# A change to a kernel

A Trainium2 kernel in Tile for eight cores. Each change is traced through the code before it is run; then its result is given, and at the end why.

## The inputs

From the reference program:

~~~python
D_MODEL = 1024
BATCH = 1
SEQ = 512
DEPTH = 2
N_BRANCH = 4
HEAD_DIM = 64
BRANCH_WIDTH = D_MODEL // N_BRANCH
N_HEADS = BRANCH_WIDTH // HEAD_DIM
NORM_EPS = 1e-6
RW_DECAY_LORA = 64
RW_AAA_LORA = 64
RW_GATE_LORA = 128
RW_DECAY_SCALE = 0.606531
RW_LN_EPS = 64e-5
SB_BLOCK = 128
RET_CHUNK = 128
RET_GN_EPS = 1e-5
ROPE_BASE = 10000.0
CONV_WIDTH = 31
CONV_LN_EPS = 1e-5
D_FF = 2816
N_EXPERTS = 8
TOP_K = 2
D_FF_EXPERT = 1408
MOE_BLOCK = 256
RW_IN = 3 * BRANCH_WIDTH + RW_DECAY_LORA + RW_AAA_LORA + RW_GATE_LORA
SB_IN = 3 * BRANCH_WIDTH
RET_IN = 4 * BRANCH_WIDTH
CONV_IN = 2 * BRANCH_WIDTH
N_IN = RW_IN + SB_IN + RET_IN + CONV_IN
MIX_SPLITS = [RW_IN, RW_IN + SB_IN, RW_IN + SB_IN + RET_IN]
RW_SPLITS = [BRANCH_WIDTH, 2 * BRANCH_WIDTH, 3 * BRANCH_WIDTH,
             3 * BRANCH_WIDTH + RW_DECAY_LORA, 3 * BRANCH_WIDTH + RW_DECAY_LORA + RW_AAA_LORA]
kernel_name = "hybrid_rwkv7_stickbreak_retnet_conformer_moe"
~~~

The reference program's inputs, by name, type and shape, before any split over the cores:

~~~text
x: bfloat16 [1, 512, 1024]
norm_mix: bfloat16 [2, 1024]
w_in: bfloat16 [2, 1024, 3328]
rw_mu: bfloat16 [2, 1024]
rw_w0: bfloat16 [2, 256]
rw_w2: bfloat16 [2, 64, 256]
rw_a0: bfloat16 [2, 256]
rw_a2: bfloat16 [2, 64, 256]
rw_g2: bfloat16 [2, 128, 256]
rw_k_k: bfloat16 [2, 256]
rw_k_a: bfloat16 [2, 256]
rw_r_k: bfloat16 [2, 4, 64]
rw_ln_w: bfloat16 [2, 256]
rw_ln_b: bfloat16 [2, 256]
sb_q_norm: bfloat16 [2, 64]
sb_k_norm: bfloat16 [2, 64]
ret_gn: bfloat16 [2, 256]
conv_dw: bfloat16 [2, 31, 256]
conv_b: bfloat16 [2, 256]
conv_ln_w: bfloat16 [2, 256]
conv_ln_b: bfloat16 [2, 256]
w_gate: bfloat16 [2, 4, 1024, 1024]
w_branch: bfloat16 [2, 4, 256, 1024]
w_out: bfloat16 [2, 1024, 1024]
norm_ffn: bfloat16 [2, 1024]
ffn_w1: bfloat16 [1, 1024, 2816]
ffn_w3: bfloat16 [1, 1024, 2816]
ffn_w2: bfloat16 [1, 2816, 1024]
router: bfloat16 [1, 1024, 8]
moe_w1: bfloat16 [1, 8, 1024, 1408]
moe_w3: bfloat16 [1, 8, 1024, 1408]
moe_w2: bfloat16 [1, 8, 1408, 1024]
~~~

## The kernel

This version passes the check below. Parts that the changes do not touch are left out, as marked.

~~~python
from contextlib import nullcontext
import numpy as np
import ml_dtypes
from concourse import mybir
import concourse.bass as bass
BF = mybir.dt.bfloat16
F32 = mybir.dt.float32
AF = mybir.ActivationFunctionType
OP = mybir.AluOpType
ALL = ("core_a", "core_b", "hbm")
GROUPS = [list(range(8))]
S = 512
D = 1024
# ... lines 14 to 25 left out
def _consts():
# ... lines 27 to 37 left out
    ms = [bd(16) * gt, (bd(32) - bd(16)) * gt, (bd(64) - bd(32)) * gt, (1 - bd(64)) * gt]
# ... lines 39 to 50 left out
    own = [np.concatenate([blk * 128 + b * 64 + np.arange(64) for blk in range(4)]) for b in range(2)]
# ... lines 52 to 55 left out
    for r in range(8):
# ... lines 57 to 63 left out
        kk = np.arange(S)
        m0 = kk[None, :256] >= o[:128, None]
        m1 = kk[None, :] >= o[128:, None]
        sb.append(np.concatenate([m0, m1], 1) * -30000.0)
# ... lines 68 to 83 left out
def kernel(tc, ins, outs):
    nc = tc.nc
    V, A, G, T = nc.vector, nc.scalar, nc.gpsimd, nc.tensor
    pid = nc.sync.partition_id()
    pidv = nc.vector.partition_id()
    h64 = (pid // 2) * 64
    pidg = nc.gpsimd.partition_id()
    h64g = (pidg // 2) * 64
# ... lines 92 to 97 stand in the diff
            tc.sbuf_pool(name="fil", bufs=1) as F, tc.psum_pool(name="ps", bufs=3) as PS, \
            tc.psum_pool(name="psr", bufs=4) as PR, \
            tc.psum_pool(name="psg", bufs=1) as PG:
        def ps(shape=(128, 512), dt=F32, tag="po"):
            return (PR if tag == "pr" else PS).tile(list(shape), dt, name="bank_" + tag, tag=tag)
        def pr(shape=(128, 512), dt=F32):
            return ps(shape, dt, "pr")
        gate_to = [None]
        def wload(out, in_):
            d = nc.sync.dma_start(out=out, in_=in_)
            if gate_to[0]:
                tc.add_manual_dep(d.ins, gate_to[0], mybir.DependencyInfo(mybir.DependencyClass.Sync, mybir.DependencyReason.DATA),
                                  reason="after the exchange")
        def load(pool, name, shape, dt, src, tag=None):
            t_ = pool.tile(list(shape), dt, name=name, tag=tag or name, bufs=2 if tag == "wi" else 1)
            wload(t_[:], src)
            return t_
        def cload(name, dt, per_core=False):
            src = cd[name]
            shp = list(src.shape)
            if per_core:
                a = src[bass.ds(pid, 1)]
                return load(CP, "c_" + name, shp[1:], dt, a.rearrange("o p f -> (o p) f"))
            return load(CP, "c_" + name, shp, dt, src[:])
        xt = P.tile([128, 4, D], BF, name="xt", tag="big0")
# ... lines 123 to 125 left out
        identb = cload("ident", BF)
        pcol = {}
        nmb = CP.tile([128, 8], BF, name="nmb")
        nc.sync.dma_start(out=nmb[:], in_=ins["norm_mix"][0].rearrange("(j p) -> p j", p=128))
        for nm in ("norm_mix", "norm_ffn"):
            pcol[nm] = CP.tile([128, 2, 8], F32, name="pf_" + nm)
        V.tensor_copy(pcol["norm_mix"][:, 0], nmb[:])
# ... lines 133 to 136 left out
        onesb = CP.tile([128, 128], BF, name="onesb")
# ... lines 138 to 141 left out
        def load_win_a(l):
            src = w_in[l].rearrange("(j p) c -> p j c", p=128)
            wi = WP.tile([128, 8, 1152], BF, name="wi", tag="wi", bufs=2)
# ... lines 145 to 150 left out
        def load_win_b(l, wi, copy):
            src = w_in[l].rearrange("(j p) c -> p j c", p=128)
# ... lines 153 to 163 left out
        def load_merge(l):
            wg = WP.tile([128, 4, 8, 128], BF, name="wg")
            for i in range(4):
                wload(wg[:, i], ins["w_gate"][l, i].rearrange("(j p) c -> p j c", p=128))
            wb = WP.tile([128, 4, 4, 128], BF, name="wb")
            for i, base in ((0, 0), (1, 64), (2, 0), (3, 64)):
                wload(wb[base:base + 64, i], ins["w_branch"][l, i].rearrange("(h p) c -> p h c", p=64))
            wo = WP.tile([128, 8, 128], BF, name="wo")
            wload(wo[:], ins["w_out"][l].rearrange("(j p) c -> p j c", p=128))
            return wg, wb, wo
        def col(name, src, n, dyn=None, dup=False):
# ... lines 175 to 179 left out
        def mu_half(dst, off, n, dyn=True):
            mu = ins["rw_mu"]
            src = mu[:, bass.ds(h64g + off, n)] if dyn else mu[:, off:off + n]
            nc.gpsimd.dma_start(out=dst, in_=src.rearrange("l c -> c l"))
        def taps(l):
            for s in range(4):
                st = (30 - s) % 4
                n = 8 if s < 3 else 7
                src = ins["conv_dw"][l][st:31:4, bass.ds(pidg * 32, 32)]
# ... lines 189 to 209 left out
        def load_params_b():
# ... lines 211 to 217 left out
            pcol["dw"] = dwf
# ... lines 219 to 223 left out
        def load_params_c():
# ... lines 225 to 227 left out
            for nm in ("conv_ln_w", "conv_ln_b"):
# ... lines 229 to 231 left out
                pcol[nm] = f_
        def load_params_d():
            for nm in ("conv_ln_w", "conv_ln_b"):
                G.tensor_scalar(pcol[nm][0:64], pcol[nm][0:64], 0.5, None, op0=OP.mult)
        def load_params_e():
            full("norm_ffn", 0)
            full("norm_mix", 1)
            full("norm_ffn", 1)
            taps(1)
        def load_lora(l):
            w2 = WP.tile([128, 64], BF, name="rw2")
            a2 = WP.tile([128, 64], BF, name="ra2")
            g2 = WP.tile([128, 64], BF, name="rg2")
            wload(w2[0:64], ins["rw_w2"][l][:, bass.ds(h64, 64)])
# ... lines 246 to 262 stand in the diff
            hi = pool.tile([128, n], BF, name=nm + "h")
            lo = pool.tile([128, n], BF, name=nm + "l")
            pows[nm] = G.tensor_tensor(r[:], src, nhalf[:, 0:n], op=OP.pow).ins
            V.tensor_copy(hi[:], r[:])
            V.tensor_tensor(lo[:], r[:], hi[:], op=OP.subtract)
            return hi, lo
        def bcast(out, parts, i0, n, m):
            for i in range(n):
# ... lines 271 to 277 stand in the diff
            return ring("rf" if dt == F32 else "rb", name, [p, n], dt)
        xown = P.tile([128, S], F32, name="xown")
        hTp = P.tile([128, 8, S + 2], BF, name="hTp")
        V.memset(hTp[:, :, 0:2], 0.0)
        hT = hTp[:, :, 2:S + 2]
        zero1 = CP.tile([128, 1], F32, name="zero1")
        V.memset(zero1[:], 0.0)
        def first_norm():
            ss = P.tile([128, 4], F32, name="ss0")
            rs = P.tile([128, 4], F32, name="rs0")
            junk = P.tile([128, D], BF, name="junk", tag="big1")
            junk2 = P.tile([128, D], BF, name="junk2", tag="hid")
            for b in range(4):
                if b % 2:
                    V.scalar_tensor_tensor(junk2[:], xt[:, b], 1.0, xt[:, b], op0=OP.mult, op1=OP.mult, accum_out=ss[:, b:b + 1])
                else:
                    A.activation(junk[:], xt[:, b], AF.Square, accum_out=ss[:, b:b + 1])
            V.tensor_scalar(rs[:], ss[:], 1.0 / D, 1e-6, op0=OP.mult, op1=OP.add)
            pw = G.tensor_tensor(rs[:], rs[:], nhalf[:, 0:4], op=OP.pow)
            dg = F.tile([128, 4, 128], BF, name="dg0", tag="b1", bufs=RB["b1"])
            for b in range(4):
                V.tensor_scalar(dg[:, b], identb[:], rs[:, b:b + 1], None, op0=OP.mult)
            for j in range(8):
                p_ = pr() if j % 2 else ps()
                for b in range(4):
                    T.matmul(p_[:, 128 * b:128 * b + 128], lhsT=xt[:, b, 128 * j:128 * j + 128], rhs=dg[:, b], start=True, stop=True)
                if j % 2:
                    A.activation(hT[:, j], p_[:], AF.Copy, scale=pcol["norm_mix"][:, 0, j:j + 1])
# ... lines 306 to 312 stand in the diff
            V.tensor_copy(xown[:], p_[:])
# ... lines 314 to 345 stand in the diff
                mv = pool.tile([128, 2, 2], F32, name=nm + "mv")
                rs = pool.tile([128, 2], F32, name=nm + "rs")
                for c in range(2):
                    with tc.issue_after(after[0]) if after else nullcontext():
                        V.bn_stats(st[:, c], src[:, c])
# ... lines 351 to 353 left out
                with tc.issue_after(after[1]) if after else nullcontext():
                    pows[nm] = G.tensor_tensor(rs[:], rs[:], nhalf[:, 0:2], op=OP.pow).ins
                for c in range(2):
                    V.tensor_scalar(yn[:, c], src[:, c], mv[:, c, 0:1], rs[:, c:c + 1], op0=OP.subtract, op1=OP.mult)
                pT = bank((128, 256), BF)
                for c in range(2):
                    T.transpose(pT[0:64, 128 * c:128 * c + 128], yn[:, c], identb[:])
# ... lines 361 to 369 stand in the diff
                    T.matmul(p_[0:m], lhsT=wi[:, j, c0:c0 + m], rhs=hT[:, j], start=(j == 0), stop=(j == 7))
                return p_
            def projq(c0):
                p_ = ps()
                for j in range(8):
                    T.matmul(p_[:, 0:256].rearrange("p (k i) -> p k i", k=4), lhsT=wi[:, j, c0:c0 + 128],
                             rhs=hT[:, j].rearrange("p (k i) -> p k i", k=4)[:, :, bass.ds(o64, 64)], start=(j == 0), stop=(j == 7))
                return p_
            def shifted(p_, n, idx, o):
                e = t256("sh", p=128)
                A.activation(e[0:n], p_[0:n, 2:258], AF.Copy, scale=pcol["omu"][0:n, idx, l:l + 1])
                V.scalar_tensor_tensor(o[0:n], p_[0:n, 1:257], pcol["mu"][0:n, idx, l:l + 1], e[0:n], op0=OP.mult, op1=OP.add)
                return o
            sbx = P.tile([128, 2048], F32, name="sbx", tag="big0")
            mtx = P.tile([128, 4096], BF, name="mtx", tag="big2")
# ... lines 385 to 388 left out
            rk = shifted(projh(0), 128, 0, t256("rk", p=128))
            wa = shifted(projh(256), 128, 2, t256("wa", p=128))
            r_ = rk[0:64]
            k_ = rk[64:128]
            kk0 = t256("kk0")
            V.tensor_scalar(kk0[:], k_, pcol["rw_k_k"][64:128, l:l + 1], None, op0=OP.mult)
            ksq0 = t256("ksq0")
            A.activation(ksq0[:], k_, AF.Square, scale=pcol["rw_k_k"][64:128, l:l + 1])
            tw = t256("tw", BF)
            A.activation(tw[0:64], wa[0:64], AF.Tanh)
            tw2 = t256("tw2", BF)
            V.tensor_copy(tw2[:], wa[64:128])
            pvv, pgg = projh(128, 64), projh(384)
            pn1 = pr((128, 8))
            for c in range(2):
                T.matmul(pn1[:, c:c + 1], lhsT=ksq0[:, 128 * c:128 * c + 128], rhs=onesf[0:64, 0:1], start=True, stop=True)
            ss1 = R.tile([128, 2], F32, name="ss1")
            V.tensor_scalar(ss1[:], pn1[:, 0:2], 1e-24, None, op0=OP.max)
            vv = shifted(pvv, 64, 1, R.tile([64, 256], BF, name="vv"))
            vb = vv[:]
            gg = shifted(pgg, 128, 3, t256("gg", p=128))
# ... lines 410 to 415 stand in the diff
            lw = t256("lw")
            A.activation(lw[:], pz[0:64, 0:256], AF.Tanh, scale=0.5, bias=pc("rw_w0"))
            ta = t256("ta")
            A.activation(ta[:], pz[0:64, 256:512], AF.Tanh, scale=0.5, bias=pc("rw_a0"))
            V.tensor_scalar(lw[:], lw[:], -0.5 * 0.606531, -0.5 * 0.606531, op0=OP.mult, op1=OP.add)
            L_ = t256("L_")
            V.tensor_tensor_scan(L_[:], scanm[:], lw[:], 0.0, op0=OP.mult, op1=OP.add)
            pkb = pr()
            bcast(pkb[0:64], rkk1, 0, 2, 64)
            kk = t256("kk")
            V.tensor_tensor(kk[:], kk0[:], pkb[0:64, 0:256], op=OP.mult)
            Pc = t256("Pc")
            A.activation(Pc[:], L_[:], AF.Exp)
            Pi = t256("Pi")
            A.activation(Pi[:], L_[:], AF.Exp, scale=-1.0)
            Pp = t256("Pp")
            V.tensor_tensor(Pp[:], L_[:], lw[:], op=OP.subtract)
            exp_last = A.activation(Pp[:], Pp[:], AF.Exp)
            km = t256("km")
            G.tensor_scalar(km[:], ta[:], pc("rw_k_a"), pc("omka"), op0=OP.mult, op1=OP.add)
            kp = t256("kp")
            V.tensor_tensor(kp[:], k_, km[:], op=OP.mult)
            bb = t256("bb")
            V.scalar_tensor_tensor(bb[:], ta[:], 1.0, kk[:], op0=OP.add, op1=OP.mult)
            ar = R.tile([64, 2, 2, 128], BF, name="ar")
            be = t256("be", BF)
# ... lines 442 to 485 left out
            for q in range(3):
# ... lines 487 to 499 left out
                p2, p1 = mm2(Yn, Tti), mm2(Tti, Yn)
# ... lines 501 to 511 left out
            for q in range(1, 4):
                pq = mm2(xm[:, q], Tti)
                Q = b2("Q")
# ... lines 515 to 518 left out
                if q < 3:
                    p1 = mm2(Q, Ti)
# ... lines 521 to 534 left out
            se = R.tile([64, 64], BF, name="se")
# ... lines 536 to 554 left out
            tgt = F.tile([64, 256], BF, name="tgt")
# ... lines 556 to 563 left out
            th = ring("b1", "cth", [128, S], BF)
# ... lines 565 to 594 left out
            prs = ps()
            T.matmul(prs[:, 0:256], lhsT=dup2[:], rhs=rq2[:], start=True, stop=True)
            rq = ring("b1", "rq", [128, 256], BF)
            A.activation(rq[:], prs[:, 0:256], AF.Copy)
            prk = proj(576)
            rkr = ring("b1", "rkr", [128, S], BF)
            V.tensor_tensor(rkr[:], prk[:], rot[:], op=OP.mult)
            pqb = ps()
            bcast(pqb[0:64], rqk, 0, 2, 64)
            V.tensor_tensor(qn_, qs, pqb[0:64, 0:256], op=OP.mult)
            pkb2 = ps()
            bcast(pkb2[0:64], rqk, 2, 4, 64)
            V.tensor_tensor(kn_, ks, pkb2[0:64], op=OP.mult)
            pcv = ps()
            if True:
                for m in range(8):
                    T.matmul(pcv[0:32], lhsT=dwl[:, m], rhs=u4[:, 32 - 4 * m:32 - 4 * m + S], start=(m == 0), stop=(m == 7))
            cw = ring("b1", "cw", [32, S], BF)
            A.activation(cw[:], pcv[0:32], AF.Identity, scale=0.5, bias=pcol["conv_b"][0:32, l:l + 1])
            pcw = ps((128, 8, 32), BF)
            for s in range(8):
                T.transpose(pcw[0:64, s], cw[:, 64 * s:64 * s + 64], identb[0:32, 0:32])
            cu = F.tile([64, 8, 32], BF, name="cu")
            V.tensor_copy(cu[:], pcw[0:64])
            if l == 0:
                with tc.issue_after(u4_last.ins):
# ... lines 621 to 627 stand in the diff
            om = mix[:, 0:1536].bitcast(F32)
            at = mix[:, 1536:2304]
            for q, (o, n, co) in enumerate(((0, 256, 0), (256, 512, 257))):
                p_ = ps()
                T.matmul(p_[:, 0:n], lhsT=qn_[:, 128 * q:128 * q + 128], rhs=kn_[:, 0:n], start=True, stop=False)
                T.matmul(p_[:, 0:n], lhsT=identb[:], rhs=sbneg[:, o:o + n], start=False, stop=True)
                A.activation(om[:, o:o + n], p_[:, 0:n], AF.Tanh, scale=0.0625)
                V.tensor_scalar(om[:, o:o + n], om[:, o:o + n], -0.5, 0.5, op0=OP.mult, op1=OP.add)
                V.tensor_tensor_scan(C[:, co:co + n][:, ::-1], om[:, o:o + n][:, ::-1], zero1[:].to_broadcast([128, n]), 1.0, op0=OP.mult, op1=OP.add)
                V.tensor_tensor(at[:, o:o + n], C[:, co + 1:co + n + 1], C[:, co:co + n], op=OP.subtract)
# ... lines 638 to 641 left out
            for js, o, n in (((0, 1), 0, 512), ((2, 3), 512, 256)):
                p_ = ps()
# ... lines 644 to 646 left out
            pro = ps((128, 2, 64))
# ... lines 648 to 651 left out
            ptt = ps((128, 6, 128), BF)
            for j in range(6):
                T.transpose(ptt[:, j], at[:, 128 * j:128 * j + 128], identb[:])
            att = F.tile([128, 6, 128], BF, name="att")
            A.activation(att[:], ptt[:], AF.Copy)
            pso = ps()
# ... lines 658 to 666 stand in the diff
            E = R.tile([64, 2, 128], BF, name="E")
            V.tensor_tensor(E[:], pe[0:64], ar[:, :, 1], op=OP.add)
            V.tensor_scalar(tg[:], tg[:], 0.5, 0.5, op0=OP.mult, op1=OP.add)
            rkk = t256("rkk", BF)
            V.scalar_tensor_tensor(rkk[:], r_, pc("rw_r_k"), kp[:], op0=OP.mult, op1=OP.mult)
            pbg = pr()
            T.matmul(pbg[0:64, 0:256], lhsT=onesb[0:64, 0:64], rhs=rkk[:], start=True, stop=True)
            T.matmul(pbg[0:64, 256:512], lhsT=g2t[:], rhs=tg[:], start=True, stop=True)
            bon = t256("bon")
            V.tensor_tensor(bon[:], pbg[0:64, 0:256], vb, op=OP.mult)
            gate = t256("gate", BF)
            A.activation(gate[:], pbg[0:64, 256:512], AF.Copy)
            glw = t256("glw")
            A.activation(glw[:], pbg[0:64, 256:512], AF.Copy, scale=pc("rw_ln_w"))
            s0 = R.tile([64, 64], BF, name="s0")
            s0_in = V.tensor_scalar(s0[:], sg[:, bass.ds((pidv // 2) * 2, 1), :].rearrange("p o k -> p (o k)"), flag[:], None, op0=OP.mult)
            pows["s0"] = s0_in.ins
            psC = pr((128, 64))
            T.matmul(psC[0:64], lhsT=phi[:, 0], rhs=s0[:], start=True, stop=True)
            s1 = R.tile([64, 64], BF, name="s1")
            V.scalar_tensor_tensor(s1[:], psC[0:64], pend[:, 0:1], st1f[:], op0=OP.mult, op1=OP.add)
            py = pr((128, 2, 64))
# ... lines 689 to 702 stand in the diff
            with tc.issue_after(s0_in.ins):
                V.bn_stats(cst[:], crf)
            V.bn_aggr(cmv[:], cst[:])
            crs = R.tile([64, 1], F32, name="crs")
            V.tensor_scalar(crs[:], cmv[:, 1:2], 1e-5, None, op0=OP.add)
            with tc.issue_after(sg_sent):
                G.tensor_tensor(crs[:], crs[:], nhalf[0:64, 0:1], op=OP.pow)
            cn = ring("b1", "cn", [64, 256], BF)
            V.tensor_scalar(cn[:], crf, cmv[:, 0:1], crs[:], op0=OP.subtract, op1=OP.mult)
            pct = ps((128, 4, 64), BF)
            for q in range(4):
                T.transpose(pct[0:64, q], cn[:, 64 * q:64 * q + 64], identb[0:64, 0:64])
            cht = ring("sf", "cht", [64, 2, 4, 64])
            ch, cth = cht[:, 0], cht[:, 1]
# ... lines 717 to 824 stand in the diff
                    V.tensor_copy(xtok[:, b], p_[:])
            t4 = lambda nm, dt=F32: P.tile([128, 4], dt, name=nm)
            t48 = lambda nm: P.tile([128, 4, 8], F32, name=nm)
            bc = lambda a: a.unsqueeze(2).to_broadcast([128, 4, 8])
            lgl, lg, mx, le, ge = t48("lgl"), t48("lg"), t48("mx"), t48("le"), t48("ge")
            V.tensor_copy(lgl[:], pl[:, :, 8:16])
            V.tensor_tensor(lg[:], pl[:, :, 0:8], lgl[:], op=OP.add)
            V.tensor_tensor(le[:], lg[:], oneh[:].unsqueeze(1).to_broadcast([128, 4, 8]), op=OP.mult)
            lo = t4("lo")
            V.reduce_sum(lo[:], le[:], axis=mybir.AxisListType.X)
# ... lines 835 to 839 left out
            V.reduce_sum(rank[:], le[:], axis=mybir.AxisListType.X)
            V.tensor_scalar(sel[:], rank[:], 1.5, None, op0=OP.is_lt)
            V.tensor_copy(selb[:], sel[:])
            pp = pr((128, 8))
            T.matmul(pp[:, 0:4], lhsT=ltri[:], rhs=selb[:], start=True, stop=False)
            for b in range(1, 4):
                T.matmul(pp[:, b:4], lhsT=onesb[:], rhs=selb[:, 0:4 - b], start=False, stop=(b == 3))
            for b in range(4):
                T.matmul(pp[:, 4:5], lhsT=onesb[:], rhs=selb[:, b:b + 1], start=(b == 0), stop=(b == 3))
# ... lines 849 to 851 left out
            cnt = P.tile([128, 1], mybir.dt.int32, name="cnt")
            V.tensor_copy(cnt[:], pp[:, 4:5])
            for b in range(4):
                V.max(mx[:, b], lg[:, b])
            gt_ = t4("gt_")
            V.scalar_tensor_tensor(gt_[:], lo[:], 2.0, mx[:, :, 0], op0=OP.mult, op1=OP.subtract)
            V.tensor_tensor(gt_[:], gt_[:], mx[:, :, 1], op=OP.subtract)
# ... lines 859 to 865 stand in the diff
                hid = P.tile([128, 5632], BF, name="mhid", tag="hid")
                hd = hid[:, 0:nt * n].rearrange("p (f c) -> p f c", f=nt)
                Pm = hid[:, 2816:2816 + 4 * n].rearrange("p (b c) -> p b c", b=4)
                Pg = hid[:, 2816 + 4 * n:2816 + 8 * n].rearrange("p (b c) -> p b c", b=4)
                xy = P.tile([128, 4096], BF, name="mxy", tag="big2")
                Xg = xy[:, 0:8 * n].rearrange("p (j c) -> p j c", j=8)
                Y = xy[:, 2048:4096].rearrange("p (t c) -> p t c", t=2)
                pos_ = pos
                if s0:
                    pos_ = P.tile([128, 4], F32, name="pos_")
                    V.tensor_scalar(pos_[:], pos[:], float(-s0), None, op0=OP.add)
                for b in range(4):
                    V.tensor_scalar(Pm[:, b], iota[:, 0:n], pos_[:, b:b + 1], rs[:, b:b + 1], op0=OP.is_equal, op1=OP.mult)
                for j in range(8):
                    p_ = ps()
                    for b in range(4):
                        T.matmul(p_[:, 0:n], lhsT=xtok[:, b, 128 * j:128 * j + 128], rhs=Pm[:, b], start=(b == 0), stop=(b == 3))
                    if j % 2:
                        A.activation(Xg[:, j], p_[:, 0:n], AF.Copy, scale=gain[:, 1, j:j + 1])
                    else:
                        V.tensor_scalar(Xg[:, j], p_[:, 0:n], gain[:, 1, j:j + 1], None, op0=OP.mult)
                for b in range(4):
                    V.tensor_scalar(Pg[:, b], iota[:, 0:n], pos_[:, b:b + 1], gt_[:, b:b + 1], op0=OP.is_equal, op1=OP.mult)
                ms = [(t0, min(128, n - t0)) for t0 in range(0, n, 128)]
                pgt = []
                for t0, m in ms:
                    p_ = pr((128, 512), BF)
                    for b in range(4):
                        T.transpose(p_[0:m, 128 * b:128 * b + 128], Pg[:, b, t0:t0 + m], identb[:])
                    g_ = ring("b1", "pgt", [128, S], BF)
                    V.tensor_copy(g_[0:m], p_[0:m])
                    pgt.append(g_)
                for f in range(nt):
                    p1 = ps((128, 512))
                    for k, w in ((0, w1), (1, w3)):
                        for j in range(8):
                            T.matmul(p1[:, 256 * k:256 * k + n], lhsT=w[:, j, 128 * f:128 * f + 128], rhs=Xg[:, j], start=(j == 0), stop=(j == 7))
                    th = ring("sf", "mth", [128, n])
                    A.activation(th[:], p1[:, 0:n], AF.Tanh, scale=0.5)
                    V.scalar_tensor_tensor(th[:], th[:], 1.0, p1[:, 0:n], op0=OP.add, op1=OP.mult)
                    V.tensor_tensor(hd[:, f], th[:], p1[:, 256:256 + n], op=OP.mult)
                for i, (t0, m) in enumerate(ms):
                    for k in range(2):
                        p_ = ps()
                        for f in range(nt):
                            T.matmul(p_[0:m], lhsT=hd[:, f, t0:t0 + m], rhs=w2[:, f, 512 * k:512 * k + 512], start=(f == 0), stop=(f == nt - 1))
                        if k:
# ... lines 913 to 939 stand in the diff
            load_params_b()
        lora = load_lora(0)
        scanm = cload("scanm", BF)
        mask4 = cload("mask4", BF)
# ... lines 944 to 946 left out
        wc = load_win_b(0, wi, lambda o, i: A.activation(o, i, AF.Copy))
# ... lines 948 to 954 left out
        V.tensor_copy(sel4[:], identb[:, 0:32])
        for s in range(1, 4):
            V.tensor_tensor(sel4[:], sel4[:], identb[:, 32 * s:32 * s + 32], op=OP.add)
# ... lines 958 to 963 left out
        fw1 = fw[:, 0:2816].rearrange("p (j c) -> p j c", j=8)
        fw3 = fw[:, 2816:5632].rearrange("p (j c) -> p j c", j=8)
        fw2 = fw[:, 5632:8704].rearrange("p (j c) -> p j c", j=3)
        nc.sync.dma_start(out=fw1, in_=ins["ffn_w1"][0].rearrange("(j p) c -> p j c", p=128))
        nc.sync.dma_start(out=fw3, in_=ins["ffn_w3"][0].rearrange("(j p) c -> p j c", p=128))
        nc.sync.dma_start(out=fw2[:, 0:2], in_=ins["ffn_w2"][0, 0:256].rearrange("(j p) c -> p j c", p=128))
        nc.sync.dma_start(out=fw2[0:96, 2], in_=ins["ffn_w2"][0, 256:352])
# ... lines 971 to 977 stand in the diff
        mergew = load_merge(1)
        gate_to[0] = last0.ins.name
# ... lines 980 to 988 stand in the diff
        gate_to[0] = None
        rtf = CP.tile([128, 8, 8], F32, name="rtf")
        rt2 = CP.tile([128, 8, 16], BF, name="rt2")
# ... lines 992 to 1005 stand in the diff
                V.tensor_copy(ot[:, b], p_[:])
            nc.sync.dma_start(out=outs[0][0, 128 * b:128 * b + 128, :], in_=ot[:, b])
~~~

## The check

Each version is built for the chip and then run in the instruction-level simulator with its race detector on. The run must end, and the outputs must be finite and agree with the reference within bounds. A version can fail by a data race, a semaphore race, a deadlock, NaN or inf, wrong values, a read of memory that it has not written, or a refusal by the build. The simulator fills memory that was never written with NaN and refuses most reads of bytes that still belong to an earlier tile. Tile gives a tile its slot at its first write; tiles of one tag take their slots in the order in which the code first writes them, while other ready work may be reordered; a deadlock over slots is found when the kernel is built.

## Change 1, to the kernel above

~~~diff
--- before.py
+++ after.py
@@ -92,6 +92,7 @@
     pidt = nc.tensor.partition_id()
     o64 = (pidt % 2) * 64
     o256 = (pidt % 2) * 256
+    o256v = (pidv % 2) * 256
     cd = {k: nc.inline_tensor(v, name="cst_" + k) for k, v in _consts().items()}
     with tc.sbuf_pool(name="cst", bufs=1) as CP, tc.sbuf_pool(name="wt", bufs=1) as WP, \
             tc.sbuf_pool(name="act", bufs=1) as P, tc.sbuf_pool(name="rec", bufs=1) as R, \
@@ -246,17 +247,17 @@
             wload(a2[0:64], ins["rw_a2"][l][:, bass.ds(h64, 64)])
             wload(g2[:], ins["rw_g2"][l][:, bass.ds(h64, 64)])
             return w2, a2, g2
-        def allgather(dst, src):
-            with tc.collective(replica_groups=GROUPS, shared_outs=[dst[:]], sems=1) as cc:
-                (rv,) = cc.sems
-                inc = cc.remote_dma_broadcast_einops(dst[:], src[:], remote_sem=rv, repeat="R p f -> S p R f")
-                cc.wait_inc(rv, inc, acquire=[dst[:]])
+        PAT = {"repeat": "R p f -> S p R f", "rearrange": "R p S f -> S p R f"}
+        def exchange(kind, *pairs):
+            with tc.collective(replica_groups=GROUPS, shared_outs=[d for d, _ in pairs], sems=len(pairs)) as cc:
+                for (d, a), rv in zip(pairs, cc.sems):
+                    inc = cc.remote_dma_broadcast_einops(d, a, remote_sem=rv, **{kind: PAT[kind]})
+                    cc.wait_inc(rv, inc, acquire=[d])
                 return cc.triggers[-1].ins
-        def alltoall(dst, src):
-            with tc.collective(replica_groups=GROUPS, shared_outs=[dst[:]], sems=1) as cc:
-                (rv,) = cc.sems
-                inc = cc.remote_dma_broadcast_einops(dst[:], src[:], remote_sem=rv, rearrange="R p S f -> S p R f")
-                cc.wait_inc(rv, inc, acquire=[dst[:]])
+        def allgather(*pairs):
+            return exchange("repeat", *pairs)
+        def alltoall(*pairs):
+            return exchange("rearrange", *pairs)
         pows = {}
         def rsqrt_cols(pool, src, n, nm):
             r = pool.tile([128, n], F32, name=nm)
@@ -271,7 +272,7 @@
                 for k, r in enumerate(parts):
                     T.matmul(out[:, 128 * i:128 * i + 128], lhsT=r[:, i0 + i:i0 + i + 1].to_broadcast([128, m]), rhs=identb[:],
                              start=(k == 0), stop=(k == len(parts) - 1))
-        RB = {"rf": 10, "sf": 4, "b1": 6, "rb": 12}
+        RB = {"rf": 10, "sf": 3, "b1": 6, "rb": 12}
         def ring(tag, name, shape, dt=F32):
             return (R if tag[0] == "r" else F).tile(list(shape), dt, name=name, tag=tag, bufs=RB[tag])
         def t256(name, dt=F32, p=64, n=256):
@@ -306,7 +307,7 @@
                 else:
                     V.tensor_scalar(hT[:, j], p_[:], pcol["norm_mix"][:, 0, j:j + 1], None, op0=OP.mult)
             p_ = ps((128, 512), BF)
-            xo = P.tile([128, 4, 128], BF, name="xo", tag="send")
+            xo = P.tile([128, 4, 128], BF, name="xo", tag="xb")
             V.tensor_copy(xo[:], xt[:, :, bass.ds(pidv * 128, 128)])
             for b in range(4):
                 T.transpose(p_[:, 128 * b:128 * b + 128], xo[:, b], identb[:])
@@ -314,32 +315,36 @@
             return pw.ins
         def row_rs(xg, nm):
             ss = P.tile([128, 4], F32, name=nm + "s")
-            V.reduce_sum(ss[:], xg[:, :, S:S + 8].rearrange("p r (k b) -> p b r k", k=2), axis=mybir.AxisListType.XY)
+            for h in range(2):
+                V.reduce_sum(ss[:, 2 * h:2 * h + 2], xg[:, h, :, 256:260].rearrange("p r (k b) -> p b r k", k=2), axis=mybir.AxisListType.XY)
             V.tensor_scalar(ss[:], ss[:], 1.0 / D, 1e-6, op0=OP.mult, op1=OP.add)
             rs = P.tile([128, 4], F32, name=nm)
             G.tensor_tensor(rs[:], ss[:], nhalf[:, 0:4], op=OP.pow)
             return rs
-        def norm_from(xg, gain):
+        def pre_norm(xg, gain):
+            xs = P.tile([128, 8, S + 2], BF, name="xg2", tag="big2")
+            V.memset(xs[:, :, 0:2], 0.0)
+            rr = P.tile([128, S + 2], BF, name="rr")
+            V.memset(rr[:, 0:2], 0.0)
+            for j in range(8):
+                V.tensor_scalar(xs[:, j, 2:258], xg[:, 0, j, 0:256], gain[:, j:j + 1], None, op0=OP.mult)
             rs = row_rs(xg, "nrs")
             rsb = P.tile([128, 4], BF, name="nrsb")
             V.tensor_copy(rsb[:], rs[:])
-            xs = P.tile([128, 8, S], BF, name="xg2", tag="big2")
             for j in range(8):
-                V.tensor_scalar(xs[:, j], xg[:, j, 0:S], gain[:, j:j + 1], None, op0=OP.mult)
+                last = V.tensor_scalar(xs[:, j, 258:514], xg[:, 1, j, 0:256], gain[:, j:j + 1], None, op0=OP.mult)
             pb = pr()
             bcast(pb, (rsb,), 0, 4, 128)
-            rr = ring("b1", "rr", [128, S], BF)
-            A.activation(rr[:], pb[:], AF.Copy)
-            for j in range(8):
-                last = V.tensor_tensor(hT[:, j], xs[:, j], rr[:], op=OP.mult)
-            return last
-        def layer(l):
+            A.activation(rr[:, 2:], pb[:], AF.Copy)
+            return xs, rr, last
+        def layer(l, pre=None):
             w2t, a2t, g2t = lora
             wg, wb, wo = mergew
             pc = lambda n, p=64: pcol[n][0:p, l:l + 1]
             f4 = lambda a: a.rearrange("p c t -> p (c t)")
             v2 = lambda t_: t_.rearrange("p (c t) -> p c t", c=2)
-            send = P.tile([128, S], BF, name="send", tag="send")
+            send_a = P.tile([128, 256], BF, name="send_a")
+            send_b = P.tile([128, 256], BF, name="send_b")
             mix = P.tile([128, 5632], BF, name="mix", tag="hid")
             def groupnorm(src, eps, nm, pool, yn, bank, half=False, after=None):
                 st = pool.tile([128, 2, 6], F32, name=nm + "st")
@@ -361,9 +366,14 @@
                 return pT
             def projh(c0, m=128):
                 p_ = pr()
+                src = pre[0] if pre else hTp
                 for j in range(8):
-                    T.matmul(p_[0:m, 0:258], lhsT=wi[:, j, c0:c0 + m], rhs=hTp[:, j, bass.ds(o256, 258)], start=(j == 0), stop=(j == 7))
-                return p_
+                    T.matmul(p_[0:m, 0:258], lhsT=wi[:, j, c0:c0 + m], rhs=src[:, j, bass.ds(o256, 258)], start=(j == 0), stop=(j == 7))
+                if not pre:
+                    return p_
+                pm = ring("rf", "pm", [128, 258])
+                V.tensor_tensor(pm[0:m], p_[0:m, 0:258], pre[1][0:m, bass.ds(o256v, 258)], op=OP.mult)
+                return pm
             def proj(c0, m=128):
                 p_ = ps()
                 for j in range(8):
@@ -410,6 +420,9 @@
             tg = R.tile([128, 256], BF, name="tg")
             A.activation(tg[:], gg[:], AF.Tanh, scale=0.5)
             rkk1 = rsqrt_cols(R, ss1[:], 2, "rs1")
+            if pre:
+                for j in range(8):
+                    V.tensor_tensor(hT[:, j], pre[0][:, j, 2:], pre[1][:, 2:], op=OP.mult)
             pz = pr()
             T.matmul(pz[0:64, 0:256], lhsT=w2t[0:64], rhs=tw[0:64], start=True, stop=True)
             mpz = T.matmul(pz[0:64, 256:512], lhsT=a2t[0:64], rhs=tw2[:], start=True, stop=True)
@@ -621,7 +634,7 @@
                     load_params_c()
                     load_params_d()
             cr = F.tile([64, 8, 32], BF, name="cr")
-            alltoall(cr, cu)
+            alltoall((cr[:], cu[:]))
             C = sbx[:, 768:1538]
             V.memset(C[:, 256:257], 1.0)
             V.memset(C[:, 769:770], 1.0)
@@ -658,9 +671,9 @@
             for q, js in ((0, (0, 1)), (1, (2, 3, 4, 5))):
                 for j in js:
                     T.matmul(pso[0:64, 128 * q:128 * q + 128], lhsT=vt[:, j - js[0], 0:64], rhs=att[:, j], start=(j == js[0]), stop=(j == js[-1]))
-            A.activation(send[64:128, 0:256], pso[0:64, 0:256], AF.Copy)
+            A.activation(send_a[64:128], pso[0:64, 0:256], AF.Copy)
             sg = R.tile([64, 8, 64], BF, name="sg")
-            sg_sent = allgather(sg, se)
+            sg_sent = allgather((sg[:], se[:]))
             pe = pr((128, 2, 128))
             for c in range(2):
                 T.matmul(pe[0:64, c], lhsT=gh[:, c, 0:64], rhs=MT[:, c, 1], start=True, stop=True)
@@ -689,14 +702,14 @@
             for c in range(2):
                 T.matmul(py[:, c], lhsT=MT[:, c, 3], rhs=tok[:, c, 1], start=True, stop=False)
                 T.matmul(py[:, c], lhsT=MT[:, c, 1], rhs=gh[:, c, 64:128], start=False, stop=False)
-                T.matmul(py[:, c], lhsT=E[:, c], rhs=(s0, s1)[c][:], start=False, stop=True)
+                py_last = T.matmul(py[:, c], lhsT=E[:, c], rhs=(s0, s1)[c][:], start=False, stop=True)
             bg = t256("bg")
             V.scalar_tensor_tensor(bg[:], bon[:], pc("rw_ln_b"), gate[:], op0=OP.add, op1=OP.mult)
             pyT = groupnorm(py, 64e-5, "gy", R, ring("rb", "gy", [128, 2, 64], BF), pr)
             V.tensor_tensor(glw[:], pyT[0:64, 0:256], glw[:], op=OP.mult)
-            V.tensor_tensor(send[0:64, 0:256], glw[:], bg[:], op=OP.add)
+            V.tensor_tensor(send_b[0:64], glw[:], bg[:], op=OP.add)
             prT = groupnorm(pro, 1e-5, "gr", F, ring("b1", "gr", [128, 2, 64], BF), ps, half=True, after=(s0_in.ins, sg_sent))
-            V.tensor_tensor(send[0:64, 256:512], prT[0:64, 0:256], tgt[:], op=OP.mult)
+            V.tensor_tensor(send_a[0:64], prT[0:64, 0:256], tgt[:], op=OP.mult)
             cst = R.tile([64, 6], F32, name="cst")
             cmv = R.tile([64, 2], F32, name="cmv")
             crf = cr[:].rearrange("p r c -> p (r c)")
@@ -717,108 +730,132 @@
             V.tensor_tensor(ch, pct[0:64], pcol["conv_ln_w"][:, l].unsqueeze(2).to_broadcast([64, 4, 64]), op=OP.mult)
             V.tensor_tensor(ch, ch, pcol["conv_ln_b"][:, l].unsqueeze(2).to_broadcast([64, 4, 64]), op=OP.add)
             A.activation(cth, ch, AF.Tanh)
-            V.scalar_tensor_tensor(send[64:128, 256:512].rearrange("p (q f) -> p q f", q=4), cth, 1.0, ch, op0=OP.add, op1=OP.mult)
+            V.scalar_tensor_tensor(send_b[64:128].rearrange("p (q f) -> p q f", q=4), cth, 1.0, ch, op0=OP.add, op1=OP.mult)
             if l == 0:
                 with tc.issue_after(pows["gy"]):
                     load_params_e()
             gts = []
             for i in range(4):
                 p_ = PG.tile([128, 512], F32, name="bank_g", tag="pg")
-                for j in range(8):
-                    T.matmul(p_[:], lhsT=wg[:, i, j], rhs=hT[:, j], start=(j == 0), stop=(j == 7))
+                with tc.issue_after(py_last.ins) if i == 3 else nullcontext():
+                    for j in range(8):
+                        T.matmul(p_[:], lhsT=wg[:, i, j], rhs=hT[:, j], start=(j == 0), stop=(j == 7))
                 g_ = mix[:, 3584 + 512 * i:4096 + 512 * i]
                 A.activation(g_, p_[:], AF.Tanh, scale=0.5)
                 gts.append(g_)
-            rb = P.tile([128, 8, S], BF, name="rb", tag="big1")
-            allgather(rb, send)
+            def gated(m_, g_, p_):
+                V.scalar_tensor_tensor(m_, g_, 1.0, p_, op0=OP.add, op1=OP.mult)
+            rb = P.tile([128, 2, 8, 256], BF, name="rb", tag="big1")
+            allgather((rb[:, 0], send_a[:]))
             mg = []
-            for i in range(4):
+            for i, base in ((1, 64), (2, 0)):
                 p_ = ps()
                 pv_ = p_[:].rearrange("p (k b i) -> p b k i", k=4, b=2)
                 for h in range(4):
-                    if i == 0:
-                        T.matmul(p_[:].rearrange("p (b t) -> p b t", b=2), lhsT=wb[0:64, 0, h],
-                                 rhs=rb[0:64, 2 * h:2 * h + 2, 0:256], start=(h == 0), stop=(h == 3))
-                    elif i < 3:
-                        base, c0 = ((64, 0), (0, 256))[i - 1]
-                        for b in range(2):
-                            T.matmul(pv_[:, b], lhsT=wb[base:base + 64, i, h],
-                                     rhs=rb[base:base + 64, 2 * h + b, c0:c0 + 256].rearrange("p (k i) -> p k i", k=4),
-                                     start=(h == 0 and b == 0), stop=(h == 3 and b == 1))
-                    else:
-                        T.matmul(p_[:].rearrange("p (s i) -> p s i", s=8), lhsT=wb[64:128, 3, h],
-                                 rhs=rb[64:128, :, 256 + 64 * h:320 + 64 * h], start=(h == 0), stop=(h == 3))
+                    for b in range(2):
+                        T.matmul(pv_[:, b], lhsT=wb[base:base + 64, i, h],
+                                 rhs=rb[base:base + 64, 0, 2 * h + b].rearrange("p (k i) -> p k i", k=4),
+                                 start=(h == 0 and b == 0), stop=(h == 3 and b == 1))
                 m_ = ring("sf", f"mg{i}", [128, S])
-                V.scalar_tensor_tensor(m_[:], gts[i][:], 1.0, p_[:], op0=OP.add, op1=OP.mult)
+                gated(m_[:], gts[i], p_[:])
                 mg.append(m_)
             V.tensor_tensor(mg[0][:], mg[0][:], mg[1][:], op=OP.add)
-            G.tensor_tensor(mg[2][:], mg[2][:], mg[3][:], op=OP.add)
-            mb = ring("b1", "mb", [128, S], BF)
-            V.tensor_tensor(mb[:], mg[0][:], mg[2][:], op=OP.add)
-            rm = P.tile([128, 8, S], BF, name="rm", tag="big0")
-            allgather(rm, mb)
-            p_ = ps()
-            for j in range(8):
-                T.matmul(p_[:], lhsT=wo[:, j], rhs=rm[:, j], start=(j == 0), stop=(j == 7))
-            V.scalar_tensor_tensor(xown[:], p_[:], 0.5, xown[:], op0=OP.mult, op1=OP.add)
+            allgather((rb[:, 1], send_b[:]))
+            rm = P.tile([128, 2, 8, 256], BF, name="rm", tag="big0")
+            mbs = []
+            for t in range(2):
+                ts = slice(256 * t, 256 * t + 256)
+                p_ = pr()
+                for h in range(4):
+                    T.matmul(p_[:, 0:256], lhsT=wb[0:64, 0, h], rhs=rb[0:64, 1, 2 * h + t], start=(h == 0), stop=(h == 3))
+                for h in range(4):
+                    T.matmul(p_[:, 256:512].rearrange("p (s i) -> p s i", s=4), lhsT=wb[64:128, 3, h],
+                             rhs=rb[64:128, 1, 4 * t:4 * t + 4, 64 * h:64 * h + 64], start=(h == 0), stop=(h == 3))
+                m0, m3 = t256(f"mg0{t}", p=128), t256(f"mg3{t}", p=128)
+                gated(m0[:], gts[0][:, ts], p_[:, 0:256])
+                V.tensor_tensor(m0[:], m0[:], mg[0][:, ts], op=OP.add)
+                gated(m3[:], gts[3][:, ts], p_[:, 256:512])
+                mb = t256(f"mb{t}", BF, p=128)
+                V.tensor_tensor(mb[:], m0[:], m3[:], op=OP.add)
+                mbs.append(mb)
+            allgather(*((rm[:, t], mbs[t][:]) for t in range(2)))
+            for t in range(2):
+                p_ = pr((128, 256))
+                for j in range(8):
+                    T.matmul(p_[:], lhsT=wo[:, j], rhs=rm[:, t, j], start=(j == 0), stop=(j == 7))
+                own = xown[:, 256 * t:256 * t + 256]
+                V.scalar_tensor_tensor(own, p_[:], 0.5, own, op0=OP.mult, op1=OP.add)
         def send_x(final=False):
-            n = S if final else S + 8
-            xb = P.tile([128, S + 8], BF, name="xb")
-            if not final:
-                sq = ring("b1", "xsq", [128, S], BF)
-                A.activation(sq[:], xown[:], AF.Square)
-                p_ = pr((128, 4))
-                for b in range(4):
-                    T.matmul(p_[:, b:b + 1], lhsT=sq[:, 128 * b:128 * b + 128], rhs=onesb[:, 0:1], start=True, stop=True)
-            V.tensor_copy(xb[:, 0:S], xown[:])
-            if not final:
-                V.tensor_copy(xb[:, S:S + 4], p_[:])
-                V.tensor_tensor(xb[:, S + 4:S + 8], p_[:], xb[:, S:S + 4], op=OP.subtract)
-            xg = P.tile([128, 8, n], BF, name="xg", tag="big0")
-            allgather(xg, xb[:, 0:n])
+            n = 256 if final else 260
+            xb = P.tile([128, 2, 260], BF, name="xb")
+            xg = P.tile([128, 2, 8, n], BF, name="xg", tag="big2" if final else "big1")
+            for h in range(2):
+                own = xown[:, 256 * h:256 * h + 256]
+                if not final:
+                    sq = ring("b1", "xsq", [128, 256], BF)
+                    A.activation(sq[:], own, AF.Square)
+                    p_ = pr((128, 4))
+                    for b in range(2):
+                        T.matmul(p_[:, b:b + 1], lhsT=sq[:, 128 * b:128 * b + 128], rhs=onesb[:, 0:1], start=True, stop=True)
+                V.tensor_copy(xb[:, h, 0:256], own)
+                if not final:
+                    V.tensor_copy(xb[:, h, 256:258], p_[:, 0:2])
+                    V.tensor_tensor(xb[:, h, 258:260], p_[:, 0:2], xb[:, h, 256:258], op=OP.subtract)
+            allgather(*((xg[:, h], xb[:, h, 0:n]) for h in range(2)))
             return xg
-        def ffn(w1, w3, w2, nf):
+        def scatter_sum(sx, rx, scale):
+            alltoall(*((rx[:, h], sx[:, h]) for h in range(2)))
+            for h in range(2):
+                p_ = pr((128, 256))
+                for r in range(8):
+                    T.matmul(p_[:], lhsT=identb[:], rhs=rx[:, h, r], start=(r == 0), stop=(r == 7))
+                own = xown[:, 256 * h:256 * h + 256]
+                V.scalar_tensor_tensor(own, p_[:], scale, own, op0=OP.mult, op1=OP.add)
+        def ffn(xs, rr, w1, w3, w2, nf):
             nt = (nf + 127) // 128
             hid = P.tile([128, nt, S], BF, name="hid", tag="hid")
             for f in range(nt):
                 m = min(128, nf - 128 * f)
                 p1, p3 = ps(), ps()
-                for j in range(8):
-                    T.matmul(p1[0:m], lhsT=w1[:, j, 128 * f:128 * f + m], rhs=hT[:, j], start=(j == 0), stop=(j == 7))
-                for j in range(8):
-                    T.matmul(p3[0:m], lhsT=w3[:, j, 128 * f:128 * f + m], rhs=hT[:, j], start=(j == 0), stop=(j == 7))
-                th = ring("sf", "fth", [128, S])
-                A.activation(th[0:m], p1[0:m], AF.Tanh, scale=0.5)
-                V.scalar_tensor_tensor(th[0:m], th[0:m], 1.0, p1[0:m], op0=OP.add, op1=OP.mult)
-                V.tensor_tensor(hid[0:m, f], th[0:m], p3[0:m], op=OP.mult)
-            sx = P.tile([128, 8, S], BF, name="sx", tag="big1")
-            for c in range(8):
-                p_ = ps()
-                for f in range(nt):
-                    m = min(128, nf - 128 * f)
-                    T.matmul(p_[:], lhsT=w2[0:m, f, 128 * c:128 * c + 128], rhs=hid[0:m, f], start=(f == 0), stop=(f == nt - 1))
-                if c % 2:
-                    A.activation(sx[:, c], p_[:], AF.Copy)
-                else:
-                    V.tensor_copy(sx[:, c], p_[:])
-            rx = P.tile([128, 8, S], BF, name="rx", tag="big2")
-            alltoall(rx, sx)
-            p_ = ps()
-            for r in range(8):
-                T.matmul(p_[:], lhsT=identb[:], rhs=rx[:, r], start=(r == 0), stop=(r == 7))
-            V.scalar_tensor_tensor(xown[:], p_[:], 0.5, xown[:], op0=OP.mult, op1=OP.add)
+                for p_, w in ((p1, w1), (p3, w3)):
+                    for a, n in ((0, 256), (256, 256)) if f == 0 else ((0, 512),):
+                        for j in range(8):
+                            T.matmul(p_[0:m, a:a + n], lhsT=w[:, j, 128 * f:128 * f + m], rhs=xs[:, j, 2 + a:2 + a + n], start=(j == 0), stop=(j == 7))
+                a1 = ring("sf", "fa1", [128, S])
+                V.tensor_tensor(a1[0:m], p1[0:m], rr[0:m, 2:], op=OP.mult)
+                th = ring("b1", "fth", [128, S], BF)
+                A.activation(th[0:m], a1[0:m], AF.Tanh, scale=0.5)
+                V.scalar_tensor_tensor(a1[0:m], th[0:m], 1.0, a1[0:m], op0=OP.add, op1=OP.mult)
+                V.tensor_tensor(a1[0:m], a1[0:m], rr[0:m, 2:], op=OP.mult)
+                V.tensor_tensor(hid[0:m, f], a1[0:m], p3[0:m], op=OP.mult)
+            sx = P.tile([128, 2, 8, 256], BF, name="sx", tag="big0")
+            for h in range(2):
+                for c in range(0, 8, 2):
+                    p_ = (ps if c % 4 else pr)()
+                    for k in range(2):
+                        for f in range(nt):
+                            m = min(128, nf - 128 * f)
+                            T.matmul(p_[:, 256 * k:256 * k + 256], lhsT=w2[0:m, f, 128 * (c + k):128 * (c + k) + 128], rhs=hid[0:m, f, 256 * h:256 * h + 256],
+                                     start=(f == 0), stop=(f == nt - 1))
+                    o = sx[:, h, c:c + 2].rearrange("p c t -> p (c t)")
+                    if c % 4:
+                        A.activation(o, p_[:], AF.Copy)
+                    else:
+                        V.tensor_copy(o, p_[:])
+            rx = P.tile([128, 2, 8, 256], BF, name="rx", tag="big2")
+            scatter_sum(sx, rx, 0.5)
         CAP = 192
         def moe(xg, rt2, w1, w3, w2):
-            xtok = P.tile([128, 4, D], BF, name="xtok", tag="big1")
+            xtok = P.tile([128, 4, D], BF, name="xtok", tag="big0")
             rs = row_rs(xg, "mrs")
             pl = pr((128, 4, 16))
             for b in range(4):
                 for j in range(8):
-                    T.matmul(pl[:, b], lhsT=xg[:, j, 128 * b:128 * b + 128], rhs=rt2[:, j], start=(j == 0), stop=(j == 7))
+                    T.matmul(pl[:, b], lhsT=xg[:, b // 2, j, 128 * (b % 2):128 * (b % 2) + 128], rhs=rt2[:, j], start=(j == 0), stop=(j == 7))
             for b in range(4):
                 p_ = ps((128, 1024), BF)
                 for j in range(8):
-                    T.transpose(p_[:, 128 * j:128 * j + 128], xg[:, j, 128 * b:128 * b + 128], identb[:])
+                    T.transpose(p_[:, 128 * j:128 * j + 128], xg[:, b // 2, j, 128 * (b % 2):128 * (b % 2) + 128], identb[:])
                 if b % 2:
                     A.activation(xtok[:, b], p_[:], AF.Copy)
                 else:
@@ -859,7 +896,7 @@
             V.tensor_tensor(gt_[:], gt_[:], rs[:], op=OP.mult)
             A.activation(gt_[:], gt_[:], AF.Tanh, scale=0.5)
             V.tensor_scalar(gt_[:], gt_[:], 0.25, 0.25, op0=OP.mult, op1=OP.add)
-            sx = P.tile([128, 8, S], BF, name="sx", tag="big0")
+            sx = P.tile([128, 2, 8, 256], BF, name="sx", tag="big1")
             gain = pcol["norm_ffn"]
             def experts(s0, n, first):
                 nt = 11
@@ -913,27 +950,27 @@
                             A.activation(Y[0:m, i, 512 * k:512 * k + 512], p_[0:m], AF.Copy)
                         else:
                             V.tensor_copy(Y[0:m, i, 512 * k:512 * k + 512], p_[0:m])
-                for c in range(8):
-                    p_ = ps() if c % 2 else pr()
-                    for i, (t0, m) in enumerate(ms):
-                        T.matmul(p_[:], lhsT=Y[0:m, i, 128 * c:128 * c + 128], rhs=pgt[i][0:m], start=(i == 0), stop=(i == len(ms) - 1))
-                    if not first:
-                        V.tensor_tensor(sx[:, c], sx[:, c], p_[:], op=OP.add)
-                    elif c % 2:
-                        A.activation(sx[:, c], p_[:], AF.Copy)
-                    else:
-                        V.tensor_copy(sx[:, c], p_[:])
+                for h in range(2):
+                    for c in range(0, 8, 2):
+                        p_ = (ps if c % 4 else pr)()
+                        for k in range(2):
+                            for i, (t0, m) in enumerate(ms):
+                                T.matmul(p_[:, 256 * k:256 * k + 256], lhsT=Y[0:m, i, 128 * (c + k):128 * (c + k) + 128],
+                                         rhs=pgt[i][0:m, 256 * h:256 * h + 256], start=(i == 0), stop=(i == len(ms) - 1))
+                        o = sx[:, h, c:c + 2].rearrange("p c t -> p (c t)")
+                        if not first:
+                            V.tensor_tensor(o, o, p_[:], op=OP.add)
+                        elif c % 4:
+                            A.activation(o, p_[:], AF.Copy)
+                        else:
+                            V.tensor_copy(o, p_[:])
             experts(0, CAP, True)
             rc = nc.values_load(cnt[0:1, 0:1], min_val=0, max_val=S)
             for s0 in range(CAP, S, CAP):
                 with tc.If(rc > s0):
                     experts(s0, min(CAP, S - s0), False)
-            rx = P.tile([128, 8, S], BF, name="rx", tag="big2")
-            alltoall(rx, sx)
-            p_ = ps()
-            for r in range(8):
-                T.matmul(p_[:], lhsT=identb[:], rhs=rx[:, r], start=(r == 0), stop=(r == 7))
-            V.tensor_tensor(xown[:], xown[:], p_[:], op=OP.add)
+            rx = P.tile([128, 2, 8, 256], BF, name="rx", tag="big0")
+            scatter_sum(sx, rx, 1.0)
         load_params_a()
         wi = load_win_a(0)
         with tc.issue_after(first_norm()):
@@ -971,7 +1008,7 @@
         layer(0)
         wi = load_win_a(1)
         wc = load_win_b(1, wi, G.tensor_copy)
-        last0 = norm_from(send_x(), pcol["norm_ffn"][:, 0])
+        xs, rr, last0 = pre_norm(send_x(), pcol["norm_ffn"][:, 0])
         gate_to[0] = last0.ins.name
         lora = load_lora(1)
         gate_to[0] = pows["s0"].name
@@ -980,9 +1017,9 @@
         mw3 = load(WP, "mw3", [128, 8, 1408], BF, ins["moe_w3"][0, 0].rearrange("(j p) c -> p j c", p=128))
         rt = load(WP, "rt", [128, 8, 8], BF, ins["router"][0].rearrange("(j p) c -> p j c", p=128))
         gate_to[0] = None
-        ffn(fw1, fw3, fw2, 352)
+        ffn(xs, rr, fw1, fw3, fw2, 352)
         xg = send_x()
-        lastn = norm_from(xg, pcol["norm_mix"][:, 1])
+        xs, rr, lastn = pre_norm(xg, pcol["norm_mix"][:, 1])
         gate_to[0] = lastn.ins.name
         mw1 = load(WP, "mw1", [128, 8, 1408], BF, ins["moe_w1"][0, 0].rearrange("(j p) c -> p j c", p=128))
         mw2 = load(WP, "mw2", [128, 11, D], BF, ins["moe_w2"][0, 0].rearrange("(j p) c -> p j c", p=128), tag="wi")
@@ -992,14 +1029,14 @@
         V.tensor_tensor(rtf[:], rt[:], pcol["norm_ffn"][:, 1].unsqueeze(2).to_broadcast([128, 8, 8]), op=OP.mult)
         V.tensor_copy(rt2[:, :, 0:8], rtf[:])
         V.tensor_tensor(rt2[:, :, 8:16], rtf[:], rt2[:, :, 0:8], op=OP.subtract)
-        layer(1)
+        layer(1, (xs, rr))
         moe(send_x(), rt2, mw1, mw3, mw2)
         xf = send_x(True)
         ot = P.tile([128, 4, D], BF, name="ot", tag="big1")
         for b in range(4):
             p_ = ps((128, 1024), BF)
             for j in range(8):
-                T.transpose(p_[:, 128 * j:128 * j + 128], xf[:, j, 128 * b:128 * b + 128], identb[:])
+                T.transpose(p_[:, 128 * j:128 * j + 128], xf[:, b // 2, j, 128 * (b % 2):128 * (b % 2) + 128], identb[:])
             if b % 2:
                 A.activation(ot[:, b], p_[:], AF.Copy)
             else:
~~~

### Trace

1. The diff, hunk by hunk.
 - `o256v`: a vector-engine register holding 0 or 256.
 - `exchange`: one collective with `sems=len(pairs)`, destinations now slices.
 - `RB["sf"]` goes from 4 to 3.
 - `xo` moves to tag `xb`; `send` becomes `send_a` and `send_b`, 512 B each.
 - `row_rs` and `pre_norm`: `xg` is `[128,2,8,260]`, `xs` is `[128,8,514]` in `big2`, `rr` is `[128,514]`.
 - `projh`: reads `pre[0]` and scales by `pre[1]` into `pm` (ring `rf`, 258 columns); `hT` is written later in the layer.
 - Gate 3: `issue_after(py_last.ins)`.
 - Merge: `rb[128,2,8,256]`; branches 1 and 2 first, then 0 and 3 per token half, sharing one `pr()` bank; `rm` has two halves.
 - `send_x`, `scatter_sum`, `ffn`, `moe`: halves, with tags swapped among `big0`, `big1` and `big2`.
 - The tail takes `xf[:, b // 2, j, ...]`.

2. Exchange. For two pairs, `zip(pairs, cc.sems)` gives each broadcast its own `rv`, and `cc.wait_inc(rv, inc, acquire=[d])` waits on that one. Can one pair's increments satisfy the other's wait? No: `sems=len(pairs)` separates them. If wait 0 precedes send 1 on an engine, every core has already sent pair 0, so there is no cycle. The two `rb` exchanges are separate collectives over disjoint slices.

3. Space. `xb` is 2·260·2 = 1040 B, as before, and holds `xo` (1024 B). Growth: `rr` 1028 B, padded to 1056; `big2` 8224 against 8192; `big1` 8320 against 8192; ten `rf` slots at 1032 B, padded to 1056, instead of 1024. Saved: one `sf` slot of 2048 B, and 128 B in `big0`. The net falls. Banks: 3 + 4 + 1 = 8, unchanged.

4. Slots of the large tags. Layer 1: `xs` holds `big2`, and `mtx` asks for the same tag. Does `mtx` need its slot before `xs` is finished? The readers of `xs` are the four `projh` calls and `V.tensor_tensor(hT[:, j], pre[0][:, j, 2:], ...)`. None of them reads `mtx`, so `mtx` can wait. The lines between 385 and 388 are left out.
 In `moe`, `xg` is in `big1` and `sx` also; `xg` is last read by `row_rs`, the `pl` matmuls and the transposes into `xtok`, all ahead of `sx`. `xtok` in `big0` is followed by `rx`, after the last `experts`. The final `xg` takes `big2` after `xy`; `ot` takes `big1` after `sx`. No cycle.

5. Ring counts. `sf` per layer: `cht`, `mg1`, `mg2`, three tiles for three slots; `cht` is freed by the write of `send_b[64:128]`, before its exchange. `rf`: around `gg` the live tiles are at most `rk`, `wa`, `kk0`, `ksq0`, two `pm`, two `sh` and `gg`, nine of ten, and each `pm` is freed by its own `shifted`. Closed by `RB["rf"]` = 10.

6. `pre_norm` and `projh`. Columns 0:2 of `xs` and `rr` are memset; `xs[:, j, 2:258]` and `258:514` are both written; `A.activation(rr[:, 2:], pb[:], AF.Copy)` fills 512 columns. With `o256v` = 256 the window is 256:514, the full width. `pm` multiplies one PSUM operand by one SBUF operand, which is legal. In the row sums, columns 256:258 are high parts and 258:260 low parts; `(k b)` with k=2 gives b=2 blocks per half, landing in `ss[:, 2h:2h+2]`. These agree with the writer in `send_x`.

7. `ffn` algebra. a1 = p1·rr; (tanh(a1/2)+1)·a1·rr·p3 equals twice silu(a1) times rr·p3, and `scatter_sum(sx, rx, 0.5)` halves it. For f = 0 the bank takes two column groups one after the other. Does the second `start=True` harm the first? It clears the written bits, not the data, and the first group has stopped, so its sums stand. All these matmuls contract 128 rows.

8. Merge indices. Branch 1 reads `rb[64:128, 0]` (the attention half of `send_a`), branch 2 `rb[0:64, 0]`, branch 0 `rb[0:64, 1, 2h+t]`, branch 3 `rb[64:128, 1, 4t:4t+4, 64h:64h+64]`. Each matches the writer and the earlier token order. Values are right if the writes land.

9. Merge banks. For t = 0, `p_ = pr()` is one bank. The first loop:
 `T.matmul(p_[:, 0:256], lhsT=wb[0:64, 0, h], rhs=rb[0:64, 1, 2 * h + t], ...)`
 contracts SBUF partitions 0 to 63, the upper rows of the array. The second:
 `T.matmul(p_[:, 256:512]..., lhsT=wb[64:128, 3, h], rhs=rb[64:128, 1, ...], ...)`
 contracts partitions 64 to 127, the lower rows. Both write all 128 output partitions of the same 2 KiB bank. Does anything keep the h = 3 matmul of branch 0 apart from the h = 0 matmul of branch 3? Both need only `wb` and `rb[:, 1]`, ready together, and they follow each other on TensorE's queue.

10. Does queue order suffice? The Trainium skill's page on TensorE says that matmuls in distinct row groups run concurrently, starting about 4 ns apart; finishing in order does not separate them. Its PSUM page says that different row tiles may not access one PSUM bank at the same time, that software must synchronise them, and that two such writes of one tiling mode into one bank × quadrant raise `PSUM_COLLISION`. Tile orders two TensorE instructions of one tensor by queue only, and different row tiles are the stated exception to that being enough. No other engine's work stands between the loops: `gated(m0...)` and `gated(m3...)` both come after them.

11. Is this new? The removed merge gave each branch its own `p_ = ps()`, so rows 0:64 and 64:128 never met in a bank. Elsewhere the printed mixed-height groups, such as `pbg` (64 rows, then `g2t` on 128) and `py` (128, then `E` on 64), share array rows, so they are not disjoint row tiles. `pz` has both operands based at 0, through the copy `tw2`. Branches 1 and 2 still use separate `ps()` tiles. The pair in step 9 is therefore the only printed one with disjoint rows in one bank, and it occurs for t = 0 and 1 in both layers.

12. Remaining places. `issue_after(py_last.ins)` holds gate 3 behind `py`, which needs no gate. `experts` puts two column groups with the same row range in one bank, in sequence. `own` halves of `xown` are disjoint. The tail indices b // 2 and b % 2 cover 512 tokens.

13. Weighing. Slots, space, semaphores, values and initial writes close on the printed lines. The sole fault is the shared bank of step 9, first met in layer 0's merge at t = 0: two TensorE writes from different row tiles that nothing but queue order separates. The forecast is a PSUM bank conflict, reported as a race; the remaining doubt is whether the check models row-tile concurrency.

Verdict before the run: it fails with a data race (chance of passing: 30 in 100).

### Result

The version failed with a data race.

~~~text
concourse.bass_interp.WorkerRaceCondition: Worker process crashed during simulation: 1 (exit code 1), 2 (exit code 1), 3 (exit code 1), 5 (exit code 1), 6 (exit code 1), 7 (exit code 1)
Worker 1 raised bass_rust.PsumBankConflict: PSUM bank conflict (core 0): PE WRITE(bank_pr_1034) and the earlier PE WRITE(bank_pr_1034) both use PSUM bank 5, partitions 0-31, and nothing orders them: the earlier instruction is PE instruction #700 and engine PE is only synchronized with PE instructions through #660. PSUM collision: two Tensor Engine matmuls from different row tiles (stationary operands at SBUF partitions 0 and 64, tiling mode 64x128) write the same PSUM bank quadrant (partitions 0-127 and 0-127) without ordering. The PE array runs different row tiles of one tiling mode concurren [cut]
Prior Instruction I-1038 :  PE Matmult out=[dt.float32@bank_pr_1034_set:[[512, 128], [1, 256]]] in=[dt.bfloat16@rb_1001_set+3584:[[4096, 64], [1, 256]], dt.bfloat16@wb_321_set+384:[[2048, 64], [1, 128]]] start_tensor_calc=False stop_tensor_calc=True tile_size=(64, 128) tile_position=(0, 0) ldweights=False  layer=timed_kernel
Current Instruction I-1039 :  PE Matmult out=[dt.float32@bank_pr_1034_set+256:[[512, 128], [1, 256]]] in=[dt.bfloat16@rb_1001_set+264192:[[4096, 64], [256, 4], [1, 64]], dt.bfloat16@wb_321_set+132608:[[2048, 64], [1, 128]]] start_tensor_calc=True stop_tensor_calc=False tile_size=(64, 128) tile_position=(64, 0) ldweights=False  layer=timed_kernel
Prior Instruction Traceback:
File "kernel.py", line 1008, in kernel
layer(0)
File "kernel.py", line 770, in layer
T.matmul(p_[:, 0:256], lhsT=wb[0:64, 0, h], rhs=rb[0:64, 1, 2 * h + t], start=(h == 0), stop=(h == 3))
~~~

## Trying a fix

Step 9 of the trace found this fault. I-1038, the h = 3 matmul of branch 0 at (0, 0), and I-1039, the h = 0 matmul of branch 3 at (64, 0), are its pair; bank_pr_1034 is its `pr()` tile, in bank 5. PE is synchronized only through #660.

~~~diff
--- before.py
+++ after.py
@@ -766,14 +766,14 @@
             for t in range(2):
                 ts = slice(256 * t, 256 * t + 256)
-                p_ = pr()
+                p_, p3_ = pr(), ps((128, 256))
                 for h in range(4):
                     T.matmul(p_[:, 0:256], lhsT=wb[0:64, 0, h], rhs=rb[0:64, 1, 2 * h + t], start=(h == 0), stop=(h == 3))
                 for h in range(4):
-                    T.matmul(p_[:, 256:512].rearrange("p (s i) -> p s i", s=4), lhsT=wb[64:128, 3, h],
+                    T.matmul(p3_[:].rearrange("p (s i) -> p s i", s=4), lhsT=wb[64:128, 3, h],
                              rhs=rb[64:128, 1, 4 * t:4 * t + 4, 64 * h:64 * h + 64], start=(h == 0), stop=(h == 3))
                 m0, m3 = t256(f"mg0{t}", p=128), t256(f"mg3{t}", p=128)
                 gated(m0[:], gts[0][:, ts], p_[:, 0:256])
                 V.tensor_tensor(m0[:], m0[:], mg[0][:, ts], op=OP.add)
-                gated(m3[:], gts[3][:, ts], p_[:, 256:512])
+                gated(m3[:], gts[3][:, ts], p3_[:])
                 mb = t256(f"mb{t}", BF, p=128)
                 V.tensor_tensor(mb[:], m0[:], m3[:], op=OP.add)
~~~

Branch 3 gets its own bank from tag `po`, so live tiles keep the two row tiles apart; a reused bank waits for its vector read, which follows its matmuls. The total stays 8 banks. `po` takes four tiles in the merge for three slots, each freed by its own `gated` before anything depends on a later one, so no cycle is seen. The build already accepted the SBUF slots. The remaining risk is a later race or wrong value that the early stop hid. Chance of passing: 80 in 100.

The patched version passed the check.

The run confirms that a separate `ps((128, 256))` bank for branch 3 removes the conflict, and that the check finds no further race, slot fault or wrong value behind it; the patched version was not run on a chip. The patch cures the fault, since the two row tiles no longer write one bank. It gives up only the change's sharing of one bank by both products in each token half. The printed lines show no other place to mend.

## Why change 1 failed

The deciding rule is on the Trainium skill's PSUM page: different row tiles may not access one bank at the same time, and software must keep them apart. Before the change, each branch's own `p_ = ps()` did that. A chip would be harmed too: the page measured error 1004 for such pairs from 4 columns per matmul, and these write 256 (this kernel on a chip: not run).

The trace in hindsight. Steps 9 and 10 decided it: they named the exact pair and the rule that makes queue order insufficient. Step 11 correctly found what protected these products before. One statement in step 2 is false: `cc.wait_inc` does not itself wait but only declares the count, and this core's later reads and writes of the `acquire=` slice wait for it; that no cycle arises still holds. The result settles step 13's doubt whether the check models row-tile concurrency: it does. The patched version keeps the other changes and passed, so the slots, ring counts, exchanges and values that steps 2 to 8 relied on held in the check. Step 4 rested partly on lines left out near `mtx`. No second fault showed.

To carry over. When a change packs two matmul groups into one PSUM tile, compare the start partitions and heights of their stationary operands: groups of one tiling mode on disjoint row ranges that write the same bank and quadrant need separate banks, or a wait or an explicit drain between the first group and the second. Disjoint columns and one queue are not enough.
